# A change to a kernel

A Trainium2 kernel in raw Bass. Each change is traced through the code before it is run; then its result is given, and at the end why.

## The inputs

From the reference program:

~~~python
D_MODEL = 1024
BATCH = 1
SEQ = 512
DEPTH = 1
GRID_W = 64
CTX_LEN = 256
MIX_W = D_MODEL
NA_HEADS = 8
NA_HEAD_DIM = 64
NA_W = NA_HEADS * NA_HEAD_DIM
NA_KH = 8
NA_KW = 16
SGU_GROUPS = 8
SGU_W = MIX_W - NA_W
SGU_GROUP_DIM = SGU_W // SGU_GROUPS
SGU_CHUNK = 128
IN_COLS = 3 * NA_W + 2 * SGU_W
N_GROUPS = 4
EXPERTS_PER_GROUP = 4
N_EXPERTS = N_GROUPS * EXPERTS_PER_GROUP
TOP_K = 2
D_EXPERT = D_MODEL // 2
N_MOD = 6
EPS = 1e-6
DEPTH_2 = 2
D_MIX = D_MODEL
D_CONV = D_MIX // 4
D_LRU = D_MIX // 4
D_ATTN = D_MIX // 2
CONV_KERNEL = 31
LRU_HEADS = 4
LRU_HEAD_DIM = D_LRU // LRU_HEADS
LRU_CONV = 4
LRU_C = 8.0
HEAD_DIM = 64
N_Q_HEADS = D_ATTN // HEAD_DIM
N_KV_HEADS = 2
GQA_REP = N_Q_HEADS // N_KV_HEADS
KV_DIM = N_KV_HEADS * HEAD_DIM
WINDOW = 128
BLOCK = 128
REL_BUCKETS = 32
REL_MAX_DIST = 128
D_FF = 2816
ALPHA = (2.0 * DEPTH_2) ** 0.25
BETA = (8.0 * DEPTH_2) ** -0.25
LN_EPS = 1e-5
D_IN = 2 * D_CONV + 2 * D_LRU + D_ATTN + 2 * KV_DIM
def setup_inputs(seed=0):
    out = dict(first_inputs(seed))
    for name, value in second_inputs(seed + 1).items():
        if name != "x":
            out[name + "_2"] = value
    return out
def setup_inputs(seed=0):
    import zlib
    import numpy as np
    out = dict(_drawn_inputs(seed))
    spreads = {}
    factors = {'q_gain': 8.0,
     'k_gain': 8.0,
     'rpb': 8.0,
     'sgu_ln': 200.0,
     'sgu_b': 200.0,
     'out_gain': 16.587,
     'rg_b': 200.0,
     're_b': 200.0,
     'conv_dw_b_2': 8.0,
     'conv_ln_g_2': 3.138,
     'conv_ln_b_2': 8.0,
     'lru_conv_b_2': 3.857,
     'lru_ba_2': 64.0,
     'lru_bx_2': 31.638,
     'attn_sinks_2': 23.436,
     'rg_w': 2.889,
     're_w': 3.533,
     'w1': 2.746,
     'rel_bias_2': 2.782}
    for name, (base, spread) in spreads.items():
        noise = np.random.default_rng([zlib.crc32(name.encode()), seed]).standard_normal(out[name].shape)
        drawn = base * np.exp(spread * noise) if base else spread * noise
        out[name] = __import__('jax').numpy.asarray(drawn.astype(out[name].dtype))
    for name, factor in factors.items():
        out[name] = (out[name] * factor).astype(out[name].dtype)
    return out
~~~

## The kernel

This version passes the check below. Parts that the changes do not touch are left out, as marked.

~~~python
import concourse.bass as bass
from concourse import mybir
from contextlib import ExitStack
import numpy as np
import math
f32 = mybir.dt.float32
f32r = mybir.dt.float32r
ALU = mybir.AluOpType
ACT = mybir.ActivationFunctionType
AX = mybir.AxisListType
ds = bass.ds
P = 128
SEQ = 512
D = 1024
KC = D // P
TB = SEQ // P
HALF = 512
LAYERS = 2
D_FF = 2816
FC = D_FF // P
# ... lines 21 to 43 left out
GRID = 64
KW = 16
RP = 2 * GRID - 1
NDR = 15
WCOLS = 32
QCOLS = 16
# ... lines 50 to 52 left out
GROUPS, EPG, EXPERTS = 4, 4, 16
D_EXP = 512
MAX_BLOCKS = 23
# ... lines 56 to 59 left out
    def __init__(self, at, pairs=0):
        self.at, self.pairs, self.slot = at, pairs, at % 2
# ... lines 62 to 67 left out
        self.nc, self.A, self.PS = nc, A, PS
        self.rows = nc.dram_tensor("dist_rows", [QH, P, DIST], f32, kind="Internal").ap()
        self.bucket_hot, self.relb = room[0:32, 0, 0:DIST], room[0:32, 0, DIST:DIST + QH]
        self.mask, self.by_dist = room[:, 0, HALF:HALF + DIST], room[:, 1, 0:DIST]
        self.wide = room[0:32, 1, HALF:HALF + P]
        self.loaded, self.widened, self.product, self.ready, self.stored = [sem("dist_" + n) for n in ("loaded", "widened", "product", "ready", "stored")]
# ... lines 74 to 94 left out
def shared(nc, ctx):
    S = Shared()
    sb = lambda n, shape, dt=f32: ctx.enter_context(nc.sbuf_tensor(n, shape, dt))
    sem = lambda n: ctx.enter_context(nc.semaphore(n))
    S.xtok = sb("xtok", [P, TB, D])
    S.xT_hi = sb("xT_hi", [P, KC, SEQ], f32r)
    S.xT_lo = sb("xT_lo", [P, KC, SEQ], f32r)
    S.raw = sb("w_raw", [P, 4, D])
    S.whi = sb("w_part_hi", [P, 2, D], f32r)
    S.wlo = sb("w_part_lo", [P, 2, D], f32r)
    S.ident = sb("identity", [P, P])
    S.PS = ctx.enter_context(nc.psum_tensor("PS", [P, 8, 512], f32))
    S.w_loaded = [sem("w_loaded0"), sem("w_loaded1")]
    S.w_hi, S.w_lo, S.w_used = sem("w_hi_ready"), sem("w_lo_ready"), sem("w_used")
    return S
def first_block(nc, ctx0, S, A, stop=None):
    xtok, xT_hi, xT_lo, raw, whi, wlo, ident, PS = S.xtok, S.xT_hi, S.xT_lo, S.raw, S.whi, S.wlo, S.ident, S.PS
    w_loaded, w_hi, w_lo, w_used = S.w_loaded, S.w_hi, S.w_lo, S.w_used
    ctx = ctx0.enter_context(ExitStack())
    own_sems = []
    def sem(n):
        own_sems.append(nc.alloc_semaphore(n))
        return own_sems[-1]
    def sb(c, n, shape, dt=f32):
        return c.enter_context(nc.sbuf_tensor(n, shape, dt))
# ... lines 120 to 123 left out
    def split_hi(t):
        nc.scalar.wait_ge(w_loaded[t.slot], t.loads())
        if t.plus(-1) > 0:
            nc.scalar.wait_ge(w_used, t.plus(-1))
        nc.scalar.activation(whi[:, t.slot, :], raw[:, t.slot, :], ACT.Copy).then_inc(w_hi, 1)
    def split_lo(t):
        nc.vector.wait_ge(w_hi, t.plus(1))
        nc.vector.tensor_tensor(wlo[:, t.slot, :], raw[:, t.slot, :], whi[:, t.slot, :].bitcast(f32), ALU.subtract).then_inc(w_lo, 1)
    def product(out, a, a_at, b, b_at, first, last):
        nc.tensor.matmul(out, a[0][a_at], b[0][b_at], start=first, stop=False)
        nc.tensor.matmul(out, a[0][a_at], b[1][b_at], start=False, stop=False)
        return nc.tensor.matmul(out, a[1][a_at], b[0][b_at], start=False, stop=last)
# ... lines 136 to 144 left out
    ys = nc.dram_tensor("expert_rows", [MAX_BLOCKS * P, D], f32, kind="Internal").ap()
    xs_rows = nc.dram_tensor("slot_rows", [(MAX_BLOCKS + 1) * P, D], f32, kind="Internal").ap()
    s_in, s_c, s_cb, s_scb = sem("x_loaded"), sem("c_loaded"), sem("c_silu"), sem("c_bcast")
    ADA_LOADS = ((0, 4), (4, 8), (8, 12), (12, 14), (14, 16))
    s_aw = [sem(f"ada_w{k}") for k in range(len(ADA_LOADS))]
    s_brow, s_x = sem("ada_bias_rows"), sem("x_in")
    s_cl, a_hi, a_lo, a_used = sem("c_parts"), sem("ada_hi"), sem("ada_lo"), sem("ada_used")
    s_rows, s_wide, s_out, s_xn = sem("ada_rows"), sem("ada_spread"), sem("ada_out"), sem("x_normed")
# ... lines 153 to 174 left out
    with nc.Block() as block:
# ... lines 176 to 192 left out
        def _(act):
            def rows_out(n):
                act.wait_ge(a_used, KC * (n + 1) - WHOLE)
                nc.scalar.activation(five_rows[0:4, n, :], PS[0:4, rows_bank[n]:rows_bank[n] + 2, :].rearrange("p a n -> p (a n)"), ACT.Copy).then_inc(s_rows, 1)
# ... lines 197 to 303 left out
        kc, of_ctx = i % KC, i // KC
# ... lines 305 to 308 left out
        src, b, s, (hi, _), full = chunk(i)
# ... lines 310 to 315 left out
        nc.scalar.activation(hi, src, ACT.Identity, bias=b, scale=s).then_inc(hi1, 1)
    def modulate_dve(dve, i):
        src, b, s, (hi, lo), full = chunk(i)
# ... lines 319 to 328 left out
    late = ((3, 0.0), (4, 1.0), (5, 0.0), (2, 0.0))
# ... lines 330 to 583 left out
    S.distance_rows = DistanceRows(nc, raw, sem, A, PS)
# ... lines 585 to 600 left out
    with nc.Block() as block:
# ... lines 602 to 736 left out
        def _(dve):
# ... lines 738 to 758 left out
            def finish(u):
                h = u // 2
                dve.wait_ge(a_o, u + 1)
                at = u % 2 * 2
                V.tensor_tensor(ona[:, at:at + 2, h * HD:(h + 1) * HD], PS[:, 6 + u % 2, 0:2 * P].rearrange("p (b d) -> p b d", d=P)[:, :, h % 2 * HD:(h % 2 + 1) * HD],
                                dn[:, u % 4, :].unsqueeze(2).to_broadcast([P, 2, HD]), ALU.mult).then_inc(a_oo, 1)
# ... lines 765 to 798 left out
            finish(PAIRS_ - 1)
    s_sr, tr5, hi5, rd5 = [sem("mrg_" + n) for n in ("root", "tr", "hi", "ready")]
    s_late_in = sem("late_rows_loaded")
    s_n, s_rows, s_sum = sem("mrg_norm"), sem("mrg_rows_out"), sem("mrg_rows_summed")
    MERGE_ORDER = [4, 5, 6, 7, 0, 1, 2, 3]
    s_z2, s_xsz = sem("zeros_set_again"), sem("slots_cleared")
    with nc.Block() as block:
        @block.gpsimd
        def _(pool):
            nc.gpsimd.memset(sqb[:, 0:2, :], 0.0).then_inc(s_z2, 1)
            pool.wait_ge(s_z2, 1)
            pool.dma_start(xs_rows.rearrange("(j p) d -> p j d", p=P),
                           sqb[:, 0:2, :].rearrange("p a n -> p (a n)").unsqueeze(1).to_broadcast([P, MAX_BLOCKS + 1, D])).then_inc(s_xsz, 16)
# ... lines 812 to 821 left out
        def _(act):
            def turn(i):
# ... lines 824 to 829 left out
                nc.scalar.activation(xT_hi[:, kc, :], PS[:, 4 + i % 4, :], ACT.Copy, scale=out_gT[:, kc:kc + 1]).then_inc(hi5, 1)
# ... lines 831 to 839 left out
            nc.scalar.activation(ssum[:, 0:TB], ssum[:, 0:TB], ACT.Sqrt, bias=eps6[:, 0:1], scale=1.0 / HALF).then_inc(s_sr, 1)
# ... lines 841 to 851 left out
        def _(dve):
# ... lines 853 to 890 left out
            for b in range(TB):
                dve.wait_ge(s_rows, b + 1)
                residual(b, 1)
        @block.tensor
        def _(pe):
# ... lines 896 to 904 left out
            for n in range(8):
# ... lines 906 to 910 left out
                for b in range(TB):
# ... lines 912 to 914 left out
                    if n == 7:
                        last.then_inc(s_rows, 1)
# ... lines 917 to 925 left out
    table.close()
    keep.close()
    under.close()
# ... lines 929 to 934 stand in the diff
    slot_i = sb(moe, "slot_index", [P, 2, TB], mybir.dt.int32)
# ... lines 936 to 941 stand in the diff
    def e_raw(s):
        s %= RAW
        if 4 <= s < 8:
# ... lines 945 to 954 left out
    def part(flat, more, s):
        s %= PART
        return more[:, s, :] if s < 2 else flat[:, s - 2, :]
    e_whi = lambda s: part(flat_hi, whi, s)
    e_wlo = lambda s: part(flat_lo, wlo, s)
    e_hi, e_lo, e_used, e_sc, e_xs, e_xt, e_xh, e_xl, e_sl, e_hd, e_tr, e_hh, e_hl, e_y, e_st, e_all = [
        sem("ex_" + n) for n in ("hi", "lo", "used", "rows_scattered", "rows_loaded", "rows_tr", "rows_hi", "rows_lo", "silu", "hid", "tr",
                                 "hT_hi", "hT_lo", "y", "store", "all_stored")]
    e_half, e_half_hi, e_half_lo = [sem("ex_first_half_" + n) for n in ("tr", "hi", "lo")]
    class At:
        def __init__(self, j, n, back=0, turns=None):
            self.first = isinstance(j, int) and j == back
            self.n = n
            self.slot = n if self.first else FIRST + n
            turns = turns if turns is not None else 0 if self.first else j - (1 + back)
            done = n + 1 if self.first else FIRST + n + 1
            self.done = turns * NT + done
            self.free = turns * NT + (done - PART)
            self.loads = turns * 16 + 16 * (self.slot // RAW + 1)
    def tail(engine):
        near, last = [engine.value_load(plan[0:1, at:at + 1], min_val=EXPERTS - 2, max_val=MAX_BLOCKS) for at in (26, 25)]
        return lambda n: At(None, n, turns=near), lambda n: At(None, n, turns=last), last
    def wait_lo(engine, t):
        engine.wait_ge(e_lo, t.done)
    def expert_lo(t):
        nc.vector.wait_ge(e_hi, t.done)
        nc.vector.tensor_tensor(e_wlo(t.slot), e_raw(t.slot), e_whi(t.slot).bitcast(f32), ALU.subtract).then_inc(e_lo, 1)
    def scatter(i):
        k, b = i // TB, i % TB
        nc.gpsimd.indirect_dma_start(out=xs_rows[:, :], out_offset=bass.IndirectOffsetOnAxis(ap=slot_i[:, k, b:b + 1], axis=0), in_=hf[:, b, :], in_offset=None).then_inc(e_sc, 16)
# ... lines 985 to 992 left out
    lower = sb(rt, "before", [P, P])
    ones = sb(rt, "ones_rt", [P, P])
    first4 = sb(rt, "first4", [P, 4])
    jrow = sb(rt, "block_numbers", [P, P])
    lgT = sb(rt, "logitsT", [20, SEQ])
# ... lines 998 to 1000 left out
    r1 = sb(rt, "r1", [P, 4, TB])
    r16 = sb(rt, "r16", [P, 8, TB, 16])
    unit16 = sb(rt, "ones_row", [P, 16])
    cnt = sb(rt, "counts", [P, 6, 16])
    jk = sb(rt, "slot_constants", [P, 2, 16])
    over = sb(rt, "over", [P, 16, 3])
# ... lines 1007 to 1014 stand in the diff
        sp.dma_start(rbT[0:4, :], A["rg_b"][0].unsqueeze(1)).then_inc(q_ld, 16)
        sp.dma_start(rbT[4:20, :], A["re_b"][0].rearrange("g e -> (g e)").unsqueeze(1)).then_inc(q_ld, 16)
        for n in range(FIRST - 2):
            load_up(sp, n, slice(0, 1), n)
        for n in range(RAW - FIRST):
            load_up(sp, FIRST + n, slice(1, 2), n)
        sp.wait_ge(q_n, TB)
        for n in range(FIRST - 2, FIRST):
            load_up(sp, n, slice(0, 1), n)
        sp.dma_start(gf_row[:, :], late_rows[2, :].partition_broadcast(P)).then_inc(gf_loaded, 16)
    def router_pool(pool):
# ... lines 1026 to 1028 left out
        pool.drain().then_inc(q_x, 1)
        pool.wait_ge(q_slots, 1)
        for i in range(5):
            scatter(i)
    def router_act(act):
        def expert_hi(n):
            t = At(0, n)
            act.wait_ge(e_ld[t.slot % RAW], t.loads)
            nc.scalar.activation(e_whi(t.slot), e_raw(t.slot), ACT.Copy).then_inc(e_hi, 1)
        for kc in range(0, KC, 2):
            act.wait_ge(q_tr, kc + 1)
            nc.scalar.activation(hfT[:, kc, :], PS[:, kc, :], ACT.Copy).then_inc(q_ev, 1)
        for b in range(TB):
            act.wait_ge(q_n, b + 1)
            nc.scalar.activation(hf_hi[:, b, :], hf[:, b, :], ACT.Copy).then_inc(q_hh, 1)
        act.wait_ge(q_lgT, 1)
        nc.scalar.activation(lgT[:, :], PS[0:20, 0, :], ACT.Identity, bias=rbT[:, 0:1]).then_inc(q_lgT_out, 1)
        for n in range(3):
            expert_hi(n)
        act.wait_ge(q_e1, 2)
        nc.scalar.activation(r1[:, 2, :], r1[:, 1, :], ACT.Exp).then_inc(q_e2, 1)
        nc.scalar.activation(r80[:, 5, 0:TB, :], r80[:, 4, 0:TB, :], ACT.Exp).then_inc(q_e2, 1)
        for n in range(3, PART):
            expert_hi(n)
        for h in range(2):
            act.wait_ge(q_in, h + 1)
            nc.scalar.activation(xs_tok[:, h * HALF:(h + 1) * HALF], PS[:, 6 + h, :], ACT.Copy).then_inc(q_xs, 1)
# ... lines 1056 to 1063 left out
        for kc in range(KC):
# ... lines 1065 to 1083 left out
    def router_dve(dve):
        V = nc.vector
        TT, TS, STT = V.tensor_tensor, V.tensor_scalar, V.scalar_tensor_tensor
        dr = dve.drain
# ... lines 1088 to 1099 left out
        for kc in range(1, KC, 2):
# ... lines 1101 to 1112 left out
        top_1, top_2, gap, which = [top[:, k, :] for k in range(4)]
# ... lines 1114 to 1145 left out
        dve.wait_ge(q_rk, 1)
# ... lines 1147 to 1176 left out
        V.tensor_copy(slot_i[:, :, :], slots[:, :, :]).then_inc(q_slots, 1)
        TT(r1[:, 0, :], slots[:, 0, :], slots[:, 1, :], ALU.min)
        dr()
        TT(in_first[:, :, :], jrow[:, :].unsqueeze(1).to_broadcast([P, TB, P]), r1[:, 0, :].unsqueeze(2).to_broadcast([P, TB, P]), ALU.is_equal).then_inc(q_slots, 1)
        TT(bj[:, :, :], cnt[:, 2, :].unsqueeze(1).to_broadcast([P, 24, 16]), jmore[:, 0, :].unsqueeze(2).to_broadcast([P, 24, 16]), ALU.is_le)
        dr()
        V.tensor_reduce(bjf[:, 0:24], bj[:, :, :], AX.X, ALU.add)
        dr()
        STT(bjf[:, 0:24], bjf[:, 0:24], float(EXPERTS - 1), jmore[:, 1, :], ALU.min, ALU.add)
        for at, more in ((24, 0), (25, 1), (26, 2)):
            TS(bjf[:, at:at + 1], cnt[:, 2, 15:16], float(EXPERTS - more), None, ALU.add)
        dr()
# ... lines 1189 to 1194 stand in the diff
        V.tensor_reduce(r1[:, 1, :], r80[:, 5, 0:TB, :], AX.X, ALU.add)
        TS(r1[:, 3, :], r1[:, 2, :], 1.0, None, ALU.add)
        dr()
        TT(r1[:, 3, :], r1[:, 3, :], r1[:, 1, :], ALU.mult)
# ... lines 1199 to 1207 stand in the diff
    KE = D_EXP // P
    sb(ex, "line_pad_rows", [P, 48])
    yb = sb(ex, "y_buf", [P, D])
    xs_hi = sb(ex, "rows_T_hi", [P, KC, P], f32r)
    xs_lo = sb(ex, "rows_T_lo", [P, KC, P], f32r)
    sl = sb(ex, "silu_e", [P, D_EXP])
# ... lines 1214 to 1220 stand in the diff
            sp.dma_start(xs_tok[:, :], xs_rows[ds(j * P, P), :]).then_inc(e_xs, 16)
        for n in range(RAW - FIRST, FIRST):
            wait_lo(sp, At(0, n - RAW + FIRST))
            load_up(sp, FIRST + n, slice(1, 2), n)
        sp.wait_ge(q_plan, 1)
        n_blocks = sp.value_load(plan[0:1, 24:25], min_val=EXPERTS, max_val=MAX_BLOCKS)
        Near, Last, before_last = tail(sp)
# ... lines 1228 to 1230 left out
        for k in range(4):
            wait_lo(sp, At(0, k + 4))
            load_down(sp, FIRST + 8 + k, slice(0, 1), k)
        with sp.Fori(2, n_blocks) as j:
            e = sp.value_load(plan[0:1, ds(j, 1)], min_val=0, max_val=EXPERTS - 1)
            for n in range(8):
                wait_lo(sp, At(j, n, 1))
# ... lines 1238 to 1242 left out
            for k in range(4):
                wait_lo(sp, At(j, 8 + k, 1))
                load_down(sp, FIRST + 8 + k, ds(e, 1), k)
        sp.wait_ge(e_xt, n_blocks)
        rows(n_blocks)
        e = sp.value_load(plan[0:1, ds(n_blocks - 1, 1)], min_val=0, max_val=EXPERTS - 1)
        for k in range(4):
            wait_lo(sp, Near(k))
            load_down(sp, FIRST + k, ds(e, 1), k)
# ... lines 1252 to 1261 stand in the diff
        def rows_T(n, more):
            if more:
                pe.wait_ge(e_xs, 16 * n - 16)
            for kc in range(KC):
                if kc == KC // 2 and not more:
                    last.then_inc(e_half, 1)
                if kc % (KC // 2) == 0 and not more:
                    pe.wait_ge(q_xs, 2 * kc // KC + 1)
                last = nc.tensor.transpose(PS[:, kc // 4, (kc % 4) * P:(kc % 4 + 1) * P], xs_tok[:, kc // 2 * 2 * P:(kc // 2 + 1) * 2 * P].rearrange("t (p k) -> t k p", k=2)[:, kc % 2, :], ident[:, :])
            last.then_inc(e_xt, 1)
        def up(t):
            n = t.n
            wait_lo(pe, t)
            for kk in range(2):
                kc = n % 4 * 2 + kk
                last = product(PS[:, 2 + n // 4, :], XS, (slice(None), kc), (e_whi(t.slot), e_wlo(t.slot)), (slice(None), slice(kk * D_EXP, (kk + 1) * D_EXP)), kc == 0, kc == KC - 1)
            last.then_inc(e_used, 1)
        def down(t, k):
            wait_lo(pe, t)
            for h in range(2):
                last = product(PS[:, 6 + h, :], HT, (slice(None), k), (e_whi(t.slot), e_wlo(t.slot)), (slice(None), slice(h * HALF, (h + 1) * HALF)), k == 0, k == KE - 1)
            last.then_inc(e_used, 1)
        def hidden_T(n):
# ... lines 1285 to 1294 stand in the diff
            up(At(0, n))
            if n == 5:
                rows_T(2, True)
        with pe.Fori(1, n_blocks) as j:
            pe.wait_ge(e_hd, j + 1)
            pe.wait_ge(e_xl, j + 1)
            for n in range(8):
                up(At(j, n))
                if n == 0:
                    hidden_T(j)
                if n == 5:
                    rows_T(j + 2, True)
            pe.wait_ge(e_hl, j)
            pe.wait_ge(e_y, j)
            for k in range(KE):
# ... lines 1310 to 1320 stand in the diff
            act.dma_start(ys[ds(n * P - P, P), :], yb[:, :]).then_inc(e_st, 16)
        def hi(t):
            act.wait_ge(e_ld[t.slot % RAW], t.loads)
            if not (t.first and t.n < PART):
                act.wait_ge(e_used, t.free)
            nc.scalar.activation(e_whi(t.slot), e_raw(t.slot), ACT.Copy).then_inc(e_hi, 1)
        def rows_hi(n):
            act.wait_ge(e_xt, n)
            nc.scalar.activation(xs_hi[:, :, :].rearrange("p k n -> p (k n)"), PS[:, 0:2, :].rearrange("p a n -> p (a n)"), ACT.Copy).then_inc(e_xh, 1)
        def hidden_hi(n):
            act.wait_ge(e_tr, n)
            nc.scalar.activation(hT_hi[:, :, :].rearrange("p k n -> p (k n)"), PS[:, 4, :], ACT.Copy).then_inc(e_hh, 1)
        def silu(n, t):
            act.wait_ge(e_used, t.done)
            act.wait_ge(e_hd, n)
            nc.scalar.activation(sl[:, :], PS[:, 2, :], ACT.Silu).then_inc(e_sl, 1)
        for h in range(2):
            act.wait_ge(*((e_half, 1) if h == 0 else (e_xt, 1)))
            nc.scalar.activation(xs_hi[:, 4 * h:4 * h + 4, :].rearrange("p k n -> p (k n)"), PS[:, h, :], ACT.Copy).then_inc(e_xh if h else e_half_hi, 1)
        act.wait_ge(q_plan, 1)
        n_blocks = act.value_load(plan[0:1, 24:25], min_val=EXPERTS, max_val=MAX_BLOCKS)
        Near, Last, before_last = tail(act)
        for n in range(PART, FIRST):
            hi(At(0, n))
        def turn(j, first):
# ... lines 1346 to 1351 left out
            act.wait_ge(e_used, At(j, 7, 1).done)
# ... lines 1353 to 1358 left out
            if not first:
                send(j - 1)
            silu(j + 1, At(j, 3))
            hi(At(j, 10))
            hi(At(j, 11))
        turn(1, True)
        with act.Fori(2, n_blocks) as j:
            turn(j, False)
        for k in range(4):
# ... lines 1368 to 1379 stand in the diff
        def rows_lo(n):
            dve.wait_ge(e_xh, n)
            V.tensor_tensor(xs_lo[:, :, :].rearrange("p k n -> p (k n)"), PS[:, 0:2, :].rearrange("p a n -> p (a n)"), xs_hi[:, :, :].rearrange("p k n -> p (k n)").bitcast(f32), ALU.subtract).then_inc(e_xl, 1)
        def hidden(n, t):
            dve.wait_ge(e_sl, n)
            dve.wait_ge(e_used, t.done)
            V.tensor_tensor(hid[:, :], sl[:, :], PS[:, 3, :], ALU.mult).then_inc(e_hd, 1)
        def hidden_lo(n):
            dve.wait_ge(e_hh, n)
            V.tensor_tensor(hT_lo[:, :, :].rearrange("p k n -> p (k n)"), PS[:, 4, :], hT_hi[:, :, :].rearrange("p k n -> p (k n)").bitcast(f32), ALU.subtract).then_inc(e_hl, 1)
        def rows_out(n, done):
            dve.wait_ge(e_used, done)
            dve.wait_ge(e_st, 16 * n)
            V.tensor_tensor(yb[:, :], PS[:, 6:8, :].rearrange("p a n -> p (a n)"), gf_row[:, :], ALU.mult).then_inc(e_y, 1)
        V.sem_inc(e_st, 16)
        V.sem_inc(e_y, 1)
        V.sem_inc(e_hd, 1)
# ... lines 1397 to 1404 stand in the diff
        def turn(j, first):
            for n in range(5 if first else 2):
                lo(At(j, n))
            hidden(j, At(j, 7, 1))
            rows_lo(j + 1)
            for n in range(5 if first else 2, 7):
                lo(At(j, n))
# ... lines 1412 to 1414 left out
            for n in range(7, 12):
                lo(At(j, n))
        turn(1, True)
        with dve.Fori(2, n_blocks) as j:
            turn(j, False)
        lo(Last(0))
        lo(Last(1))
        hidden(n_blocks, Near(7))
        rows_out(before_last, Near(11).done)
# ... lines 1424 to 1433 stand in the diff
    def finish():
        nc.clear_and_free_semaphores(own_sems)
        nc.all_engine_barrier()
    S.finish_first = finish
# ... lines 1438 to 1444 left out
CUT = SEQ // 2
class Part:
    def __init__(self, n, hi, lo, used, free, first=0, turns=0):
        self.n, self.hi, self.lo = n, hi, lo
# ... lines 1449 to 1453 left out
def second_block(nc, ctx, S, A, out):
    xtok, xT_hi, xT_lo, ident, PS = S.xtok, S.xT_hi, S.xT_lo, S.ident, S.PS
    whi, wlo = S.whi, S.wlo
    def sem(n):
        return ctx.enter_context(nc.semaphore(n))
    def sb(c, n, shape, dt=f32):
        return c.enter_context(nc.sbuf_tensor(n, shape, dt))
    flat = lambda t: t.rearrange("p a n -> p (a n)")
# ... lines 1462 to 1468 left out
    def split_hi(t):
        nc.scalar.wait_ge(w_loaded[t.n % 4], t.loads)
        if t.free is not None:
            nc.scalar.wait_ge(w_used, t.free)
        nc.scalar.activation(t.hi, raw[t.n % 4], ACT.Copy).then_inc(w_hi, 1)
    def split_lo(t):
        nc.vector.wait_ge(w_hi, t.made)
        nc.vector.tensor_tensor(t.lo, raw[t.n % 4], t.hi.bitcast(f32), ALU.subtract).then_inc(w_lo, 1)
    def product(out, a, a_at, b, b_at, first, last):
        nc.tensor.matmul(out, a[0][a_at], b[0][b_at], start=first, stop=False, skip_group_check=True)
        nc.tensor.matmul(out, a[0][a_at], b[1][b_at], start=False, stop=False, skip_group_check=True)
        return nc.tensor.matmul(out, a[1][a_at], b[0][b_at], start=False, stop=last, skip_group_check=True)
# ... lines 1481 to 1484 left out
    FIRST = [0, 66, 88, 154, 220, 242]
# ... lines 1486 to 1493 left out
    def ffn_tile(s, k, h=None, tail=None, turns=0):
# ... lines 1495 to 1497 left out
        if k < 2 * UP_HEAD:
            at = FC - 12 + 2 * (k - 2)
# ... lines 1500 to 1558 left out
    def sums(b, h):
        at = xtok[:, b, h * HALF:(h + 1) * HALF]
# ... lines 1561 to 1576 left out
    def ln_finish_dve(dve, s, half, rows_done=None):
        at = slice(2 * half, 2 * half + 2)
# ... lines 1579 to 1592 left out
    def transposes(pe, s, half):
        if s:
            pe.wait_ge(ln_done, 2 * (s - 1) + half + 1)
        else:
            pe.wait_ge(rows_in, 2 * half + 2)
        for kc in (0, 4, 1, 5, 2, 6, 3, 7):
# ... lines 1599 to 1601 left out
    def turn_act(act, s, half, kc):
# ... lines 1603 to 1607 left out
        nc.scalar.activation(xT_hi[:, kc, cols], src, ACT.Copy).then_inc(xT_hi_ready, 1)
    def turn_dve(dve, s, half, kc):
        src, cols = turned(half, kc)
        n = (2 * s + half) * KC
        dve.wait_ge(xT_hi_ready, n + kc + 1)
        nc.vector.tensor_tensor(xT_lo[:, kc, cols], src, xT_hi[:, kc, cols].bitcast(f32), ALU.subtract).then_inc(xT_ready, 1)
    F = {n: sem(f"ffn_{n}") for n in ("silu_done", "sum_done", "h_hi_ready", "h_ready")}
# ... lines 1615 to 1620 stand in the diff
    meanvar = sb(ctx, "ln_meanvar", [P, TB, 2])
    rstd = sb(ctx, "ln_rstd", [P, TB])
    eps = sb(ctx, "ln_eps", [P, 1])
    sinks = sb(ctx, "sinks", [P, QH])
    ones_ch = sb(ctx, "ones_channels", [P, P])
    def ffn(s):
# ... lines 1627 to 1629 left out
        with ExitStack() as c:
            sb(c, f"line_pad{s}", [P, 48])
            h_hi = sb(c, f"h_hi{s}", [P, FC, SEQ], f32r)
            h_lo = sb(c, f"h_lo{s}", [P, FC, SEQ], f32r)
            silu = sb(c, f"silu{s}", [P, 2, SEQ])
            hsum = sb(c, f"hsum{s}", [P, 2, SEQ])
            H = (h_hi, h_lo)
# ... lines 1637 to 1642 stand in the diff
                def __init__(self, q, turns=0):
                    self.q, self.turns = q, turns
                    whole = q >= 2 * UP_HEAD
                    i = q - UP_HEAD if whole else q % UP_HEAD
# ... lines 1647 to 1653 left out
                    self.done = q0 + q + 1 + 2 * turns
            with nc.Block() as block:
                @block.gpsimd
                def _(pool):
                    if s == 0:
# ... lines 1659 to 1665 stand in the diff
                @block.sync
                def _(sp):
                    if s == 0:
                        S.experts_sp(sp, lambda k: load_tile(sp, Unplaced(k), up_src(0, 0, k % 2, k // 2)))
                        for b in range(TB):
                            sp.wait_ge(y_in[b], 32)
# ... lines 1672 to 1680 left out
                    if final:
                        rows = out[0].rearrange("(b p) d -> p b d", p=P)
                        for b in range(TB):
                            sp.wait_ge(rows_final, b + 1)
                            sp.dma_start(rows[:, b, :], xtok[:, b, :]).then_inc(stored, 16)
                        sp.wait_ge(stored, 16 * TB)
                @block.scalar
                def _(act):
                    def unit(w):
                        act.wait_ge(w_used, w.gate)
                        if w.q >= 2:
                            act.wait_ge(f["sum_done"], w.done - 2)
# ... lines 1693 to 1703 stand in the diff
                    else:
                        split_hi(T(2))
                        ln_root_act(act, s - 1, 1)
                        split_hi(T(3))
                    unit(Unit(0))
                    split_hi(T(4))
                    split_hi(T(5))
# ... lines 1711 to 1732 left out
                    else:
# ... lines 1734 to 1737 left out
                        split_hi(ahead.tiles[1])
                @block.vector
                def _(dve):
                    V = nc.vector
                    def unit(w):
                        dve.wait_ge(f["silu_done"], w.done)
                        dve.wait_ge(w_used, w.up)
# ... lines 1745 to 1770 stand in the diff
                        split_lo(T(3))
                        ln_finish_dve(dve, s - 1, 1)
                    unit(Unit(0))
                    split_lo(T(4))
# ... lines 1775 to 1794 left out
                    dve.wait_ge(w_used, T(N_UP + FC // 2 - 1).used)
# ... lines 1796 to 1816 left out
                def _(pe):
                    def unit(w, half=None):
                        for g, t in enumerate(w.tiles):
                            pe.wait_ge(w_lo, t.made)
                            if w.q >= 2:
                                pe.wait_ge(f["sum_done"], w.done - 2)
                            elif w.q == 1 and s:
                                pe.wait_ge(ln_var, 2 * s)
                            for kc in range(KC):
                                if half is not None and g == 0:
                                    pe.wait_ge(xT_ready, (2 * s + half) * KC + kc + 1)
# ... lines 1828 to 1836 stand in the diff
                    unit(Unit(3))
                    unit(Unit(4), 1)
                    for q in range(5, 8):
                        unit(Unit(q))
                    with pe.Fori(0, (FC - UP_HEAD) // 2) as ii:
                        for c2 in range(2):
                            unit(Unit(8 + c2, ii))
                    def down(n, blocks, last_of_second=False):
                        half, kp = n // (FC // 2), n % (FC // 2)
                        t = T(N_UP + n)
                        pe.wait_ge(w_lo, t.made)
                        if half == 0:
                            pe.wait_ge(f["h_ready"], q0 + 2 * kp + UP_HEAD + 2)
                        for b in blocks:
                            for kk in range(2):
                                kc = 2 * kp + kk
                                last = product(PS[:, (0 if half else 4) + b, :], H, (slice(None), kc, slice(b * P, (b + 1) * P)), (t.hi, t.lo),
                                               (slice(None), slice(kk * HALF, (kk + 1) * HALF)), kc == 0, kk == 1 and (last_of_second if blocks == (2, 3) else kp == FC // 2 - 1))
                        last.then_inc(w_used, 1)
# ... lines 1856 to 1871 left out
    def mixer(s):
# ... lines 1873 to 1876 left out
        with ExitStack() as c:
# ... lines 1878 to 1925 left out
            with nc.Block() as block:
# ... lines 1927 to 2070 left out
                def _(dve):
# ... lines 2072 to 2084 left out
                    def gated(half):
                        at = slice(half * CUT, (half + 1) * CUT)
# ... lines 2087 to 2090 left out
                    def tap(k, half=None):
                        at = slice(0, SEQ) if half is None else slice(half * CUT, (half + 1) * CUT)
# ... lines 2093 to 2169 left out
            with nc.Block() as block:
# ... lines 2171 to 2178 left out
                def _(pe):
                    def scores(u):
                        p, at = u % 2, 2 * (u % 2)
# ... lines 2182 to 2419 left out
def constants():
    i = np.arange(P)
    at = np.arange(3 * P)
# ... lines 2423 to 2438 left out
def laid_out(inputs):
# ... lines 2440 to 2450 left out
    qr, qc, kr, kc = np.ogrid[0:NB_ROWS, 0:QCOLS, 0:NB_ROWS, 0:WCOLS]
    def window(b):
        start = np.clip(QCOLS * b + qc - KW // 2, 0, GRID - KW)
        col = W_FROM[b] + kc
        at = np.where((col >= start) & (col < start + KW), GRID - 1 + col - QCOLS * b - qc, RP)
# ... lines 2456 to 2471 left out
def build(nc, A, out):
    with ExitStack() as ctx:
        S = shared(nc, ctx)
# ... lines 2475 to 2487 left out
~~~

## The check

Each version is built for the chip and then run in the instruction-level simulator with its race detector on. The run must end, and the outputs must be finite and agree with the reference within bounds. A version can fail by a data race, a semaphore race, a deadlock, NaN or inf, wrong values, a read of memory that it has not written, or a refusal by the build. The simulator fills memory that was never written with NaN and refuses most reads of bytes that still belong to an earlier tile.

## Change 1, to the kernel above

~~~diff
--- before.py
+++ after.py
@@ -929,6 +929,10 @@
     if stop == "attn":
         ctx.close()
         return
+    spent = [s_c, s_cb, s_scb, s_brow, s_x, s_cl, a_hi, a_lo, a_used, s_rows, s_wide, s_out]
+    nc.clear_and_free_semaphores(spent)
+    for old in spent:
+        own_sems.remove(old)
     moe = ExitStack()
     hf = sb(moe, "h_ffn", [P, TB, D])
     slots = sb(moe, "slots", [P, 2, TB])
@@ -936,6 +940,8 @@
     gates = sb(moe, "gates", [P, 2, TB])
     gf_row = sb(moe, "gf_row", [P, D])
     plan = sb(moe, "plan", [P, 32], mybir.dt.int32)
+    late_slot_i = sb(moe, "slot_index_late", [P, 32], mybir.dt.int32)
+    late = sb(moe, "late_constants", [P, 32])
     RAW, PART, FIRST, NT = 12, 6, 8, 12
     raw_more = sb(moe, "expert_w_raw", [P, RAW - 4, D])
     e_ld = [sem(f"ex_loaded{k}") for k in range(RAW)]
@@ -1007,8 +1013,8 @@
     jmore = sb(rt, "block_constants", [P, 2, 24])
     bj = sb(rt, "by_block", [P, 24, 16])
     bjf = sb(rt, "by_block_sum", [P, 32])
-    q_ld, q_n, q_tr, q_ev, q_ev_v, q_lgT, q_lgT_out, q_lg, q_e1, q_e2, q_m, q_rk, q_x, q_hh, q_slots, q_in, q_xs, q_plan = [sem("rt_" + n) for n in (
-        "loaded", "norm", "tr", "evac", "evac_v", "logitsT", "logitsT_out", "logits", "exp_in", "exp_out", "mask", "rank", "ones_set", "rows_hi", "slots", "first_hot", "first_rows", "plan_set")]
+    q_ld, q_n, q_tr, q_ev, q_ev_v, q_lgT, q_lgT_out, q_lg, q_e1, q_e2, q_m, q_rk, q_x, q_hh, q_slots, q_in, q_xs, q_plan, q_gates = [sem("rt_" + n) for n in (
+        "loaded", "norm", "tr", "evac", "evac_v", "logitsT", "logitsT_out", "logits", "exp_in", "exp_out", "mask", "rank", "ones_set", "rows_hi", "slots", "first_hot", "first_rows", "plan_set", "gates_set")]
     def router_sp(sp):
         for d, n in ((rw[:, :, :], "router_w"), (lower[:, :], "before"), (first4[:, :], "first4"), (jrow[:, :], "jrow")):
             sp.dma_start(d, A[n]).then_inc(q_ld, 16)
@@ -1189,6 +1195,12 @@
         TS(bjf[:, 0:24], bjf[:, 0:24], float(EXPERTS - 1), None, ALU.min)
         dr()
         V.tensor_copy(plan[:, 0:27], bjf[:, 0:27]).then_inc(q_plan, 1)
+        base, late_slot, pos = late[:, 0:1], late[:, 8:12], late[:, 12:16]
+        TS(base, cnt[:, 2, 15:16], float(P), float(P * (EXPERTS - 1)), ALU.mult, ALU.add)
+        TT(late_slot, slots[:, 0, :], slots[:, 1, :], ALU.max)
+        dr()
+        TT(pos, late_slot, base.to_broadcast([P, TB]), ALU.subtract)
+        TT(late[:, 16:24].rearrange("p (k b) -> p k b", k=2), slots[:, :, :], base.unsqueeze(2).to_broadcast([P, 2, TB]), ALU.is_ge)
         for n in range(2):
             expert_lo(At(0, n))
         dve.wait_ge(q_e2, 2)
@@ -1199,9 +1211,8 @@
         dr()
         V.reciprocal(gates[:, 0, :], r1[:, 3, :])
         dr()
-        TT(gates[:, 1, :], gates[:, 0, :], r1[:, 2, :], ALU.mult)
-        for n in range(2, 4):
-            expert_lo(At(0, n))
+        TT(gates[:, 1, :], gates[:, 0, :], r1[:, 2, :], ALU.mult).then_inc(q_gates, 1)
+        expert_lo(At(0, 2))
         dve.wait_ge(gf_loaded, 16)
     rt.close()
     ex = ExitStack()
@@ -1214,7 +1225,10 @@
     hid = sb(ex, "hidden_e", [P, D_EXP])
     hT_hi = sb(ex, "hidden_T_hi", [P, KE, P], f32r)
     hT_lo = sb(ex, "hidden_T_lo", [P, KE, P], f32r)
+    in_last = sb(ex, "last_slots_hot", [P, TB, P])
+    in_lastT = sb(ex, "last_slots_hotT", [P, SEQ], f32r)
     XS, HT = (xs_hi, xs_lo), (hT_hi, hT_lo)
+    l_hot, l_tr, l_hotT = sem("last_hot"), sem("last_hot_turned"), sem("last_hot_ready")
     def experts_sp(sp, first_tile):
         router_sp(sp)
         def rows(j):
@@ -1252,10 +1266,27 @@
         for k in range(4):
             wait_lo(sp, Near(8 + (k + 2) % 4))
             first_tile(k)
+        sp.wait_ge(e_st, 16 * n_blocks)
+        sp.sem_inc(e_all, 1)
     def experts_pool(pool):
         router_pool(pool)
         for i in range(5, 2 * TB):
             scatter(i)
+        G = nc.gpsimd
+        g_last = late[:, 4:8]
+        is_late, shift = (late[:, at:at + 8].rearrange("p (k b) -> p k b", k=2) for at in (16, 24))
+        pool.wait_ge(q_gates, 1)
+        G.tensor_tensor(shift, r1[:, 0, :].unsqueeze(1).to_broadcast([P, 2, TB]), slots[:, :, :], ALU.subtract)
+        pool.drain()
+        G.tensor_tensor(shift, shift, is_late, ALU.mult)
+        G.tensor_tensor(is_late, is_late, gates[:, :, :], ALU.mult)
+        pool.drain()
+        G.tensor_tensor(shift, shift, slots[:, :, :], ALU.add)
+        G.tensor_tensor(g_last, is_late[:, 0, :], is_late[:, 1, :], ALU.add)
+        G.tensor_tensor(gates[:, :, :], gates[:, :, :], is_late, ALU.subtract)
+        pool.drain()
+        G.tensor_copy(late_slot_i[:, 0:2 * TB], late[:, 24:32])
+        pool.drain()
         pool.wait_ge(e_all, 1)
     def experts_pe(pe):
         router_pe(pe)
@@ -1285,10 +1316,10 @@
             for k in range(KE):
                 last = nc.tensor.transpose(PS[:, 4, k * P:(k + 1) * P], hid[:, k * P:(k + 1) * P], ident[:, :])
             last.then_inc(e_tr, 1)
-        rows_T(1, False)
         pe.wait_ge(q_plan, 1)
         n_blocks = pe.value_load(plan[0:1, 24:25], min_val=EXPERTS, max_val=MAX_BLOCKS)
         Near, Last, before_last = tail(pe)
+        rows_T(1, False)
         for n in range(FIRST):
             if n in (0, 2):
                 pe.wait_ge(*((e_half_lo, 1) if n == 0 else (e_xl, 1)))
@@ -1310,11 +1341,20 @@
                 down(At(j, 8 + k), k)
         pe.wait_ge(e_hd, n_blocks + 1)
         hidden_T(n_blocks)
+        pe.wait_ge(l_hot, 1)
+        for b in range(TB):
+            last = nc.tensor.transpose(PS[:, 5, b * P:(b + 1) * P], in_last[:, b, :], ident[:, :])
+        last.then_inc(l_tr, 1)
         pe.wait_ge(e_hl, n_blocks)
         pe.wait_ge(e_y, n_blocks)
-        for k in range(KE):
-            down(Last(k), k)
-    def experts_act(act, first_tiles):
+        for h in range(2):
+            for k in range(KE):
+                t = Last(k)
+                if h == 0:
+                    wait_lo(pe, t)
+                last = product(PS[:, 6 + h, :], HT, (slice(None), k), (e_whi(t.slot), e_wlo(t.slot)), (slice(None), slice(h * HALF, (h + 1) * HALF)), k == 0, k == KE - 1)
+            last.then_inc(e_used, KE // 2)
+    def experts_act(act):
         router_act(act)
         def send(n):
             act.wait_ge(e_y, n + 1)
@@ -1368,12 +1408,10 @@
             hi(Last(k))
         hidden_hi(n_blocks)
         send(before_last)
+        act.wait_ge(l_tr, 1)
+        nc.scalar.activation(in_lastT[:, :], PS[:, 5, :], ACT.Copy).then_inc(l_hotT, 1)
         act.wait_ge(e_used, Near(11).done)
-        first_tiles()
-        send(n_blocks)
-        act.wait_ge(e_st, 16 * n_blocks + 16)
-        act.sem_inc(e_all, 1)
-    def experts_dve(dve, first_tiles):
+    def experts_dve(dve):
         router_dve(dve)
         V = nc.vector
         lo = expert_lo
@@ -1397,8 +1435,10 @@
         for h in range(2):
             dve.wait_ge(*((e_half_hi, 1) if h == 0 else (e_xh, 1)))
             V.tensor_tensor(xs_lo[:, 4 * h:4 * h + 4, :].rearrange("p k n -> p (k n)"), PS[:, h, :], xs_hi[:, 4 * h:4 * h + 4, :].rearrange("p k n -> p (k n)").bitcast(f32), ALU.subtract).then_inc(e_xl if h else e_half_lo, 1)
-        for n in range(4, FIRST):
+        for n in range(3, FIRST):
             lo(At(0, n))
+        dve.wait_ge(q_in, 2)
+        V.tensor_tensor(in_last[:, :, :], jrow[:, :].unsqueeze(1).to_broadcast([P, TB, P]), late[:, 12:16].unsqueeze(2).to_broadcast([P, TB, P]), ALU.is_equal).then_inc(l_hot, 1)
         dve.wait_ge(q_plan, 1)
         n_blocks = dve.value_load(plan[0:1, 24:25], min_val=EXPERTS, max_val=MAX_BLOCKS)
         Near, Last, before_last = tail(dve)
@@ -1424,10 +1464,9 @@
         hidden_lo(n_blocks)
         lo(Last(2))
         lo(Last(3))
-        dve.wait_ge(e_used, Near(11).done)
-        first_tiles()
-        rows_out(n_blocks, Last(3).done)
-    S.ys, S.slot_i, S.gates = ys, slot_i, gates
+        return Near(11).done, [Last(2 * h + 1).done for h in range(2)]
+    S.ys, S.slot_i, S.gates, S.g_last, S.gf_row = ys, late_slot_i, gates, late[:, 4:8], gf_row
+    S.e_used, S.in_lastT, S.in_lastT_ready, S.last_rows = e_used, in_lastT, l_hotT, (sl, hid)
     S.experts_sp, S.experts_pool, S.experts_pe, S.experts_act, S.experts_dve = experts_sp, experts_pool, experts_pe, experts_act, experts_dve
     for memory in (ex, moe, ctx):
         memory.close()
@@ -1615,6 +1654,7 @@
     rows_final, stored = sem("rows_final"), sem("stored")
     y_in = [sem(f"y_rows{b}") for b in range(TB)]
     rows_in, consts_set = sem("rows_added"), sem("constants_set")
+    last_y, last_y_hi, last_y_ready, last_added = [sem("last_rows_" + n) for n in ("out", "hi", "ready", "spread")]
     g_row = sb(ctx, "ln_g_row", [P, D])
     b_row = sb(ctx, "ln_b_row", [P, D])
     stats = sb(ctx, "ln_stats", [P, TB, 2, 6])
@@ -1637,6 +1677,7 @@
             tail_hi = sb(c, f"tail_hi{s}", [P, 2, D], f32r)
             tail_lo = sb(c, f"tail_lo{s}", [P, 2, D], f32r)
             T = lambda k, turns=0: ffn_tile(s, k, H, (tail_hi, tail_lo), turns)
+            y_hi, y_lo = ([h_hi[:, at + h, :] for h in range(2)] for at in (FC - 4, FC - 2))
             y_rows = [flat(t).bitcast(f32) for t in (h_lo[:, FC - 4:FC - 2, :], h_lo[:, FC - 2:, :])] + [flat(silu[:, :, :]), flat(hsum[:, :, :])] + [
                 t[:, k, :].bitcast(f32) for t in (tail_hi, tail_lo) for k in range(2)]
             class Unit:
@@ -1659,7 +1700,7 @@
                         S.experts_pool(pool)
                         for b in range(TB):
                             for k in range(2):
-                                nc.gpsimd.indirect_dma_start(out=y_rows[2 * b + k], out_offset=None, in_=S.ys[:, :], in_offset=bass.IndirectOffsetOnAxis(ap=S.slot_i[:, k, b:b + 1], axis=0)).then_inc(y_in[b], 16)
+                                nc.gpsimd.indirect_dma_start(out=y_rows[2 * b + k], out_offset=None, in_=S.ys[:, :], in_offset=bass.IndirectOffsetOnAxis(ap=S.slot_i[:, k * TB + b:k * TB + b + 1], axis=0)).then_inc(y_in[b], 16)
                         nc.gpsimd.memset(eps[:, :], LN_EPS)
                         nc.gpsimd.memset(ones_ch[:, :], 1.0 / 256.0)
                         pool.drain().then_inc(consts_set, 1)
@@ -1693,11 +1734,14 @@
                         nc.scalar.activation(silu[:, w.two, 0:w.width], PS[:, 2 * w.two, 0:w.width], ACT.Silu).then_inc(f["silu_done"], 1)
                         act.wait_ge(f["sum_done"], w.done)
                         nc.scalar.activation(h_hi[:, ds(w.i, 1), w.cols], hsum[:, w.two:w.two + 1, 0:w.width], ACT.Copy).then_inc(f["h_hi_ready"], 1)
-                    def first_tiles():
-                        for k in range(4):
-                            split_hi(T(k))
                     if s == 0:
-                        S.experts_act(act, first_tiles)
+                        S.experts_act(act)
+                        split_hi(T(0))
+                        split_hi(T(1))
+                        for h in range(2):
+                            act.wait_ge(last_y, h + 1)
+                            nc.scalar.activation(y_hi[h], S.last_rows[h][:, :], ACT.Copy).then_inc(last_y_hi, 1)
+                            split_hi(T(2 + h))
                         for kc in range(KC):
                             turn_act(act, 0, 0, kc)
                         act.wait_ge(consts_set, 1)
@@ -1745,26 +1789,42 @@
                         V.scalar_tensor_tensor(hsum[:, w.two, 0:w.width], silu[:, w.two, 0:w.width], 0.5, PS[:, 2 * w.two + 1, 0:w.width], ALU.mult, ALU.mult).then_inc(f["sum_done"], 1)
                         dve.wait_ge(f["h_hi_ready"], w.done)
                         V.tensor_tensor(h_lo[:, ds(w.i, 1), w.cols], hsum[:, w.two:w.two + 1, 0:w.width], h_hi[:, ds(w.i, 1), w.cols].bitcast(f32), ALU.subtract).then_inc(f["h_ready"], 1)
-                    def first_tiles():
-                        for k in range(2):
-                            split_lo(T(k))
                     def added(b):
                         dve.wait_ge(y_in[b], 32)
                         for k in range(2):
                             last = V.scalar_tensor_tensor(xtok[:, b, :], y_rows[2 * b + k], S.gates[:, k, b:b + 1], xtok[:, b, :], ALU.mult, ALU.add)
-                            if k == 0:
-                                dve.drain()
-                        last.then_inc(rows_in, 1)
+                            dve.drain()
+                    def added_last(b):
+                        dve.wait_ge(last_added, b + 1)
+                        at = (2 * b) % 8
+                        V.scalar_tensor_tensor(xtok[:, b, :], flat(PS[:, at:at + 2, :]), S.g_last[:, b:b + 1], xtok[:, b, :], ALU.mult, ALU.add).then_inc(rows_in, 1)
+                    def last_rows(h):
+                        dve.wait_ge(S.e_used, half_done[h])
+                        V.tensor_tensor(S.last_rows[h][:, :], PS[:, 6 + h, :], S.gf_row[:, h * HALF:(h + 1) * HALF], ALU.mult).then_inc(last_y, 1)
+                    def last_rows_lo(h):
+                        dve.wait_ge(last_y_hi, h + 1)
+                        V.tensor_tensor(y_lo[h], S.last_rows[h][:, :], y_hi[h].bitcast(f32), ALU.subtract).then_inc(last_y_ready, 1)
                     if s == 0:
-                        S.experts_dve(dve, first_tiles)
+                        ring_done, half_done = S.experts_dve(dve)
+                        last_rows(0)
+                        dve.wait_ge(S.e_used, ring_done)
+                        split_lo(T(0))
+                        last_rows_lo(0)
+                        last_rows(1)
+                        added(0)
+                        last_rows_lo(1)
+                        added(1)
+                        added_last(0)
+                        added_last(1)
+                        split_lo(T(1))
+                        for kc in range(KC):
+                            turn_dve(dve, 0, 0, kc)
                         split_lo(T(2))
                         split_lo(T(3))
-                        added(0)
-                        added(1)
-                        for kc in range(KC):
-                            turn_dve(dve, 0, 0, kc)
                         added(2)
                         added(3)
+                        added_last(2)
+                        added_last(3)
                     else:
                         ln_sums_dve(dve, 1)
                         split_lo(T(2))
@@ -1828,9 +1888,23 @@
                                 last = product(PS[:, 2 * w.two + g, 0:w.width], (t.hi, t.lo), (slice(None), slice(kc * P, (kc + 1) * P)), XT, (slice(None), kc, w.cols), kc == 0, kc == KC - 1)
                             last.then_inc(w_used, 1)
                     if s == 0:
+                        def spread(b, h):
+                            pe.wait_ge(last_y_ready, h + 1)
+                            for part in (y_hi, y_lo):
+                                last = nc.tensor.matmul(PS[:, (2 * b + h) % 8, :], S.in_lastT[:, b * P:(b + 1) * P], part[h], start=part is y_hi, stop=part is y_lo, skip_group_check=True)
+                            if h:
+                                last.then_inc(last_added, 1)
                         S.experts_pe(pe)
+                        pe.wait_ge(S.in_lastT_ready, 1)
+                        for h in range(2):
+                            spread(0, h)
+                            spread(1, h)
                         transposes(pe, 0, 0)
                     unit(Unit(0), 0)
+                    if s == 0:
+                        for b in (2, 3):
+                            spread(b, 0)
+                            spread(b, 1)
                     unit(Unit(1))
                     transposes(pe, s, 1)
                     unit(Unit(2))
~~~

### Trace

1. The diff in order.
 - After the mixer: 12 semaphores in `spent` are cleared, freed and removed from `own_sems`.
 - `late_slot_i` and `late`, [P,32] each, are added in `moe`; `q_gates` is added.
 - `router_dve`: base, late_slot, pos and is_late are written; `gates[:,1]` raises `q_gates`; `expert_lo` 2 and 3 become 2 only.
 - `in_last` and `in_lastT` are added in `ex`, with `l_hot`, `l_tr`, `l_hotT`.
 - SP raises `e_all` after `e_st >= 16*n_blocks`.
 - Pool computes shift, g_last, gates and late_slot_i.
 - PE: `rows_T(1)` moves below the plan load; bank 5 transposes; the last down is split by halves with `e_used` += 2 each.
 - ACT: `in_lastT` copy; the last send goes.
 - DVE: `lo` 3..7, `in_last`; the last rows_out goes.
 - Second block: gather indices, last_y chain, spread matmuls in banks 0..7, added_last.

2. Freed semaphores. `nc.clear_and_free_semaphores(spent)` stands after the mixer's Block closed and `under.close()`. Can an engine still be using one, or can a recycled number be incremented early? `finish` pairs the same call with `nc.all_engine_barrier()` after it; here none follows. The next `sem("ex_...")` may take a freed number. The instructions that come next lie in the next block, opened in `ffn(0)` by `with nc.Block() as block`. Every use of the 12 that is printed (`s_rows` in `rows_out`, `a_used`) sits in earlier blocks. However, `s_rows` is rebound: `s_n, s_rows, s_sum = sem("mrg_norm"), sem("mrg_rows_out"), ...`. So `spent` holds `mrg_rows_out`, waited on by DVE in the merge block, `dve.wait_ge(s_rows, b + 1)`. It is in `own_sems` too, so removal succeeds. The block's end separates that wait from the clear if a block end synchronises engines; consecutive blocks of the passing kernel reuse buffers across that edge with no semaphore. Engines between clear and next use: whichever engine clears is ordered against the others by what the clear call emits, if that carries any order (lines not printed), or by a later wait on that engine. In `finish`, the barrier after the clear serves the code that follows. An increment of a recycled number by another engine before the clear lands is the open question; whether the clear call carries its own barrier is not shown.

3. Early exit: `if stop == "attn"` precedes the clear, so that path is unaffected. The name `late` shadows the tuple `late = ((3, 0.0), ...)` in `first_block`. Do closures of the earlier blocks read it later? Block bodies run at trace time, before the rebinding, so the tuple was consumed.

4. Late constants. `cnt[:,2,15:16]` times 128 plus 128*15 gives base = P*(c+15). n_blocks is c + 16 (`at=24, more=0`), so base is the first row of the last block, n_blocks-1. late_slot is the max of the two slots; pos = max - base; negative when no late slot, hence matches no jrow. Two slots of one token go to different experts, and the last block belongs to one expert, so at most one slot is late. Scatter rows sit in `xs_rows` block slot//128, so `ys` block n_blocks-1 matches. `cnt` operand [P,1] is legal. `base.to_broadcast([P, TB])` from [P,1] is a legal stride-0 view, and base with slots precede `dr()`. is_late reads base after the same drain.

5. pos readers: DVE's `in_last` reads late[:,12:16], many instructions later on DVE, with `dr()` lines between. is_late readers: Pool waits `q_gates`, raised on `gates[:,1]` after several drains, so late[:,16:24] has landed. `gates[:,0]` likewise landed before that final TT by `dr()`.

6. Pool arithmetic. shift = min - slot; for the late (max) slot it is min - max, for the other 0. shift*is_late + slots gives the min slot for a late entry: the gather is redirected to a row already written. is_late*gates, gates - is_late zero the late gate. If min==late too? Impossible, different experts. Does anything read uninitialised columns? `late[:,24:32]` is written by Pool; late[:,4:8] too. The second op writes is_late, which the first reads, with no wait or drain between; after it `drain`. g_last reads is_late after the drain. The conversion late_slot_i copies f32 to int32 on Pool from 8 columns. Layout k*TB+b matches `S.slot_i[:, k * TB + b:...]`. Pool reads `r1[:,0]` : is r1[:,0] overwritten later? Printed router lines alter r1[:,1], r1[:,2], r1[:,3]. But `rt` is closed, and `ex` memory may reuse those bytes.

7. rt closing: `rt.close()` and then `ex` tiles `yb`, `xs_hi`, `sl`, `hid`, `in_last`. Pool's read of `r1[:,0,:]` now follows `q_gates`, with `slots` and `gates` in `moe` safe but `r1` in `rt`. Who overwrites r1's address, and is it ordered after Pool's read? Before the change r1 was read only by ACT (`r1[:,1]` Exp) and DVE. Pool reaches the r1 read only after five scatters, three more scatters and the `q_gates` wait. Pool scatters wait on `q_slots`, early. Meanwhile ACT writes `xs_hi` after `e_half`; PE's rows_T(1) waits `q_xs`; DVE writes `xs_lo`, then `in_last`. No wait of any ex writer is on Pool after `q_gates`. `e_xs` for rows j>1 plausibly follows the scatter count `e_sc` (lines 1228-1230 left out), and that does not cover Pool's r1 read, which follows the scatters.

8. Which ex tile lies over r1? Stack order in rt: lines 985-992 (some left out), lower 512 B, ones 512, first4 16, jrow 512, lgT 2048, left-out 998-1000, r1 64, r16 2048... In ex: pad 192, yb 4096, xs_hi 4096, xs_lo 4096, sl 2048, then hid, hT_hi, hT_lo 2048 each, in_last 2048, in_lastT 2048, 24 KiB in all. The left-out lines include tiles such as rw (KC*20*4 = 640), hfT (KC*512*4 = 16384), hf_hi (16384), rbT. If hfT and hf_hi come before r1, r1 begins more than 32 KiB in, past ex's 24768 bytes. `in_last` reads `jrow`, also in rt, on DVE while ex writes run: jrow read likewise requires that ex not cover it. xs_hi is written by ACT during that time, and `in_last` itself is written from `jrow`. So the author's layout must place jrow beyond ex or under nothing live; that hangs on whether hfT and hf_hi precede lines 985. `xs_tok` is likewise an rt-or-moe tile undisclosed. `sb(ex, "line_pad_rows")` shows alignment care. `ffn(0)`'s tiles (h_hi 45056 B and more) lie over these once ex, moe and ctx close.

9. That last point matters: `for memory in (ex, moe, ctx): memory.close()`, so `late`, `gates`, `gf_row`, `sl`, `hid` and `in_lastT` lie in freed space while ffn's h_hi, silu and y_rows live there. The prior code already read `S.gates` and `S.slot_i` after closing, with moe low in the stack. second_block's own tiles (g_row, b_row ...) and h_hi are allocated from that base. The y_hi and y_lo writes go to h_hi[FC-4..FC-1], offset 18*2048..22*2048 = 36864..45056; y_rows cover h_lo[FC-4:], silu, hsum and tails. Early written h columns: units 0.. write h_hi[:,0..] and the tiles T(k) use left-out placement (`at = FC - 12 + 2*(k-2)`, so k=2 goes to FC-12, k=3 to FC-10, ...). T(4) and T(5) would sit at FC-8 and FC-6; T(6) at FC-4 if UP_HEAD allows, i.e. y_hi's place. `split_hi(T(6))` comes after `unit(Unit(0))`; PE's spread(2), spread(3) follow Unit(0), before Unit(1). `k < 2*UP_HEAD` with FIRST = 66, 66 = 44+22 and UP_HEAD 4 gives k up to 7: T(6) at FC-4 and T(7) at FC-2. Does split_hi(T(6)) wait for spread of blocks 2 and 3? T(6).hi in h_hi[FC-4:FC-2] is y_hi; a write would need `t.free`, which is a `w_used` count. spread raises only `last_added`. `w_used` after Unit(1) (4 increments) implies the earlier in-order spreads completed; after Unit(0) alone (2) does not. If T(6) lies over h_lo for its lo, y_rows 0,1 also occupy h_lo[FC-4:], consumed by added(0). In the prior code that was guarded somehow by DVE, and y_hi replaces free space in h_hi. The order of ACT between T(5) and T(6) lies in left-out lines 1711-1732; `unit(Unit(1))` there would wait `w_used >= w.gate`, which follows the spreads on PE in program order, where matmuls complete in order.

10. PSUM. spread(0) uses banks 0,1; spread(1) 2,3; then `transposes` uses banks left out (turned). added_last(0) reads 0:2, added_last(1) 2:4, both before `split_lo(T(1))`, which Unit(0) awaits. DVE ordered: Unit(0) writes bank 0 after `w_lo` for T(0) and `xT_ready`, which follow added_last. T(0)'s lo precedes but kc waits `xT_ready` for g=0. Transposes for half 0 wait `rows_in >= 2`, raised by added_last, so banks 0..3 are read first. Spreads 2 and 3 use banks 4,5 and 6,7 after Unit(0), whose XT waits cover every half-0 evacuation. Then `transposes(pe,s,1)` waits rows_in >= 4. Unit 1's banks are 2,3 (w.two), no overlap with 4..7. Before, spread(0) and spread(1) overwrite banks 0..3: bank 2,3 expert up outputs were read by silu and hidden, which precede e_hd; safe by `e_hd`. Bank 0,1: rows_T(n_blocks+1)? `rows(n_blocks)` transposed within, and rows_lo completed before e_xl. Bank 5 transposes: bank 5 was unused in the expert loop; q-phase banks read long before. Bank 6: last_rows(0) reads bank 6 after h=0 increments while PE writes bank 7: different banks. Counter: Last(1).done = base + 2, Last(3).done = base + 4, and increments of KE//2 = 2 agree. ACT copies bank 5 with `l_tr`; fine.

11. last_rows: sl written by DVE after the last hidden read sl (same engine; `e_hd` lies between); hid: written after PE's hidden_T read; `half_done` implies it. yb: `send(before_last)` remains; SP waits e_st 16*n_blocks: DVE's sem_inc 16 plus n_blocks-1 sends = 16*n_blocks. Matches.

12. added: block b's two STT accumulate into xtok, with drains. gates read after Pool's change: `y_in[b]` follows Pool program order and drain. g_last the same. Race detection for in_lastT: `l_hotT` wait. spread matmuls: f32r stationary [P,128], moving y_hi f32r; out[token] = sum over slots of in_lastT[slot, token]*y. In_lastT is one-hot: exact. first two matmul parts start/stop right. `spread` needs last_y_ready h+1.

13. The DVE order: last_rows_lo(0) awaits ACT last_y_hi 1; ACT first split_hi T(0), T(1) after raw loaded; split T's loads from SP's first_tile(k) await wait_lo Near. No cycle. added(0) awaits y_in, from Pool after e_all, from SP; SP order: first_tile then e_st; e_st from act's send: done before. No cycle. T(0) lo destination after ring_done: kept.

14. Weighing. The Pool read of `r1` and DVE read of `jrow` in closed memory rest on hidden tile order; the size of hfT and hf_hi makes r1's escape likely. y_hi over h_hi and the freed semaphores rest on unseen lines. No printed line fails with certainty. The riskiest access is Pool's `r1[:,0,:]`, closed only by `q_gates` and by layout. A pass is forecast, with a data race the main alternative.

Verdict before the run: it passes the check (chance of passing: 63 in 100).

### Result

The version failed with a semaphore race.

~~~text
SemaphoreRace: SP (I-3217) increments semaphore 106:ex_loaded0 from 0 to 16 but is not ordered after Pool (I-3130), which cleared it: on hardware the increment may land before that and be discarded.
~~~

## Trying a fix

Step 2 left this edge open. Pool's I-3130 is the clear of `spent`; SP's I-3217 adds 16 to `ex_loaded0`, which likely recycles a freed number as 106. A repair must order every increment of a recycled number after the clear, as the barrier in `finish` does.

~~~diff
--- before.py
+++ after.py
@@ -932,4 +932,5 @@
     spent = [s_c, s_cb, s_scb, s_brow, s_x, s_cl, a_hi, a_lo, a_used, s_rows, s_wide, s_out]
     nc.clear_and_free_semaphores(spent)
+    nc.all_engine_barrier()
     for old in spent:
         own_sems.remove(old)
~~~

`nc.all_engine_barrier()` holds SP, and every other engine that may raise a recycled number, until Pool has cleared it. The same pair already stands in `finish`, between blocks, and it takes no new tile or named semaphore. The risk is a second fault that this one hid: Pool's read of `r1` after `rt.close()` and the writes of `y_hi` over `h_hi` rest on left-out lines. The barrier orders neither of them, yet nothing printed shows either to fail. Chance of passing: 86 in 100.

The patched version passed the check.

The run confirms that a barrier between Pool's clear and the first reuse closes the race, so the patch cures the fault; the patched version was not run on a chip. It shows no smaller order to be too little, and the overlap of engines across this edge is given up. The forecast's "between blocks" for `finish` rests on left-out lines of `second_block`. A clear ahead of the merge block, without `s_rows`, is a possible other place, also resting on left-out lines.

## Why change 1 failed

The rule is the message's: an increment of a recycled semaphore must be ordered after the clear, or it may be discarded. The end of the merge block comes before the clear and cannot supply that order. Before the change nothing was freed here, so no `ex_loaded` semaphore took a number cleared at this point.

A chip could be harmed: the Trainium skill's architecture overview has the engines run in parallel and synchronise only through semaphores. Not run on a chip.

The trace in hindsight. Step 2 reached the right place, asked whether "a recycled number be incremented early", and noted that `finish` follows its clear with a barrier while this one has none. It then left the question open, and step 14 dropped it behind "unseen lines". The printed `finish` calls `nc.all_engine_barrier()` separately, which suggests that the clear brings none. The likely first users, the `load_up` calls on SP (body not printed), needed only to be traced for a wait on Pool. The trace never followed a reused semaphore, such as `ex_loaded0`, to its first increment.

Step 7 said that the left-out wait plausibly covers the scatters; that remains unchecked. The access that step 14 called riskiest, Pool's read of `r1` after `rt.close()`, comes after the new barrier and is not ordered by it. It stands in the patched version and raised no report there.

To carry over. When a change clears and frees semaphores mid-kernel and later allocations can take their numbers, find the engine that clears and the increments of each reused number, and require every increment to be ordered after the clear; a block end before the clear does not supply that order.
